# A change to a kernel

A Trainium2 kernel in Tile. Each change is traced through the code before it is run; then its result is given, and at the end why.

## The inputs

From the reference program:

~~~python
D_MODEL = 1024
BATCH = 1
SEQ = 1024
DEPTH = 1
GRID_W = 64
CTX_LEN = 256
ATT_HEADS = 16
ATT_KV_HEADS = 4
ATT_HEAD_DIM = 64
ATT_GROUP = ATT_HEADS // ATT_KV_HEADS
WINDOW = 128
ATT_BLOCK = 128
ROPE_BASE = 10000.0
ATT_SCALE = ATT_HEAD_DIM ** -0.5
ML_HEADS = 4
ML_QK_DIM = 128
ML_V_DIM = 256
ML_CHUNK = 128
D_FF = 2816
CONV_W = 3
EPS = 1e-6
NEG_INF = -1e30
ATT_Q_W = ATT_HEADS * ATT_HEAD_DIM
ATT_KV_W = ATT_KV_HEADS * ATT_HEAD_DIM
ML_QK_W = ML_HEADS * ML_QK_DIM
ML_V_W = ML_HEADS * ML_V_DIM
ML_GATE_W = 2 * 2 * ML_HEADS
IN_SPLITS = (ATT_Q_W, ATT_KV_W, ATT_KV_W, ML_QK_W, ML_QK_W, ML_V_W, ML_V_W, ML_GATE_W, D_MODEL, D_MODEL)
IN_W = ATT_Q_W + 2 * ATT_KV_W + 2 * ML_QK_W + 2 * ML_V_W + ML_GATE_W + 2 * D_MODEL
kernel_name = "hybrid_mlstm_swa_dit_layer"
_drawn_inputs = setup_inputs
def setup_inputs(seed: int = 0) -> dict:
    key = jax.random.key(seed)
    ks = jax.random.split(key, 24)
    f32 = jnp.float32
    def nrm(k, shape, scale):
        return jax.random.normal(k, shape, f32) * scale
    gate_offset = jnp.array([0.0, 3.0], f32).reshape(1, 1, 2, 1)
    return {
        "x": nrm(ks[0], (BATCH, SEQ, D_MODEL), 1.0),
        "c": nrm(ks[1], (BATCH, D_MODEL), 1.0),
        "ctx": nrm(ks[2], (BATCH, CTX_LEN, D_MODEL), 1.0),
        "c_ctx": nrm(ks[3], (D_MODEL,), 1.0),
        "w_mod": nrm(ks[4], (DEPTH, D_MODEL, 6 * D_MODEL), 0.5 * D_MODEL ** -0.5),
        "b_mod": nrm(ks[5], (DEPTH, 6 * D_MODEL), 0.02),
        "norm1_w": 1.0 + nrm(ks[6], (DEPTH, D_MODEL), 0.02),
        "w_in": nrm(ks[7], (DEPTH, D_MODEL, IN_W), D_MODEL ** -0.5),
        "q_norm_w": 1.0 + nrm(ks[8], (DEPTH, ATT_HEAD_DIM), 0.02),
        "k_norm_w": 1.0 + nrm(ks[9], (DEPTH, ATT_HEAD_DIM), 0.02),
        "attn_sink": nrm(ks[10], (DEPTH, ATT_HEADS), 0.5),
        "ml_gate_b": gate_offset + nrm(ks[11], (DEPTH, 2, 2, ML_HEADS), 0.3),
        "ml_norm_w": 1.0 + nrm(ks[12], (DEPTH, ML_V_W), 0.02),
        "w_branch_att": nrm(ks[13], (DEPTH, ATT_Q_W, D_MODEL), ATT_Q_W ** -0.5),
        "w_branch_ml": nrm(ks[14], (DEPTH, ML_V_W, D_MODEL), ML_V_W ** -0.5),
        "w_out": nrm(ks[15], (DEPTH, D_MODEL, D_MODEL), D_MODEL ** -0.5),
        "norm2_w": 1.0 + nrm(ks[16], (DEPTH, D_MODEL), 0.02),
        "w_up": nrm(ks[17], (DEPTH, D_MODEL, 2 * D_FF), D_MODEL ** -0.5),
        "conv_w": nrm(ks[18], (DEPTH, CONV_W, 2 * D_FF), CONV_W ** -0.5),
        "conv_b": nrm(ks[19], (DEPTH, 2 * D_FF), 0.02),
        "w_down": nrm(ks[20], (DEPTH, D_FF, D_MODEL), D_FF ** -0.5),
    }
def setup_inputs(seed=0):
    import zlib
    import numpy as np
    out = dict(_drawn_inputs(seed))
    spreads = {}
    factors = {'ctx': 4.151,
     'b_mod': 2.872,
     'norm1_w': 8.0,
     'q_norm_w': 8.0,
     'k_norm_w': 8.0,
     'attn_sink': 8.0,
     'ml_norm_w': 33.067,
     'norm2_w': 8.0,
     'conv_b': 8.0}
    for name, (base, spread) in spreads.items():
        noise = np.random.default_rng([zlib.crc32(name.encode()), seed]).standard_normal(out[name].shape)
        drawn = base * np.exp(spread * noise) if base else spread * noise
        out[name] = jnp.asarray(drawn.astype(out[name].dtype))
    for name, factor in factors.items():
        out[name] = (out[name] * factor).astype(out[name].dtype)
    return out
~~~

## The kernel

This version passes the check below. Parts that the changes do not touch are left out, as marked.

~~~python
import math
from contextlib import ExitStack
import concourse.bass as bass
import concourse.tile as tile
from concourse import mybir
from concourse._compat import with_exitstack
F32 = mybir.dt.float32
F32R = mybir.dt.float32r
AF = mybir.ActivationFunctionType
ALU = mybir.AluOpType
AX = mybir.AxisListType
PSUM = bass.MemoryType.PSUM
DRAM = bass.MemoryType.DRAM
P = 128
D = 1024
L = 1024
NCTX = 256
NT = NCTX + L
KT = D // P
NB = L // P
NCB = NCTX // P
NBLK = NT // P
HD = 64
NKV = 4
GRP = 4
MLH = 4
DQK = 128
DV = 256
DVA = 258
# ... lines 30 to 35 left out
def copy_act(nc, out, in_, scale=1.0):
    nc.scalar.activation(out, in_, AF.Copy, scale=scale)
def split_from(nc, hi, lo, src, eng="v"):
    copy_act(nc, hi, src)
    (nc.vector if eng == "v" else nc.gpsimd).tensor_tensor(lo, src, hi.bitcast(F32), op=ALU.subtract)
class Weights:
    def __init__(self, nc, tc, ctx, width, bufs, raw_bufs, name):
        self.nc = nc
        self.W = width
        self.name = name
        self.n = 0
        self.rp = ctx.enter_context(tc.tile_pool(name=f"{name}_raw", bufs=raw_bufs, reuse_waits="tile"))
        self.hp = ctx.enter_context(tc.tile_pool(name=f"{name}_h", bufs=bufs, reuse_waits="tile"))
        self.lp = ctx.enter_context(tc.tile_pool(name=f"{name}_l", bufs=bufs, reuse_waits="tile"))
    def pair(self, src, n, mul=None):
# ... lines 51 to 53 left out
        raw = self.rp.tile([P, 2, self.W], F32, tag="raw", name=f"{self.name}r{i}")[:, :, :n]
# ... lines 55 to 58 left out
        lo = self.lp.tile([P, 2, self.W], F32R, tag="l", name=f"{self.name}l{i}")[:, :, :n]
        split_from(nc, h, lo, raw)
        return h, lo
    def load(self, src, n):
        out = []
        for k2 in range(KT // 2):
            h, lo = self.pair(src[:, 2 * k2 : 2 * k2 + 2, :], n)
            for j in range(2):
                out.append((h[:, j], lo[:, j]))
        return out
def mm3(nc, ps, lhs, rhs, ls, rs, start=True, stop=True):
    n = len(lhs)
    for i in range(n):
        lh, ll = lhs[i]
        rh, rl = rhs[i]
        nc.tensor.matmul(ps, lh[:, ls], rh[:, rs], start=start and i == 0, stop=False)
        nc.tensor.matmul(ps, lh[:, ls], rl[:, rs], start=False, stop=False)
        nc.tensor.matmul(ps, ll[:, ls], rh[:, rs], start=False, stop=stop and i == n - 1)
def sl(a, n):
    return slice(a, a + n)
@with_exitstack
def layer_kernel(ctx: ExitStack, tc: tile.TileContext, A: dict, out: bass.AP, dbg=None):
    nc = tc.nc
    dbg = dbg or {}
    cp = ctx.enter_context(tc.tile_pool(name="cp", bufs=1, reuse_waits="tile"))
    dr = ctx.enter_context(tc.tile_pool(name="dr", bufs=1, space=DRAM, reuse_waits="tile"))
    ident = cp.tile([P, P], F32, name="ident")
# ... lines 86 to 88 left out
    attT_d = dr.tile([2, D, L], F32, name="attT_d")
    mlT_d = dr.tile([D, L], F32, name="mlT_d")
    sga_d = dr.tile([D, L], F32, name="sga_d")
    sgm_d = dr.tile([D, L], F32, name="sgm_d")
    vecT = cp.tile([P, 256], F32, name="vecT")
# ... lines 94 to 96 left out
    hp = ph1.enter_context(tc.tile_pool(name="hTp", bufs=1, reuse_waits="tile"))
    hH = [hp.tile([P, L], F32R, name=f"hH{k}") for k in range(KT)]
    hL = [hp.tile([P, L], F32R, name=f"hL{k}") for k in range(KT)]
    hT = list(zip(hH, hL))
    gtile = hp.tile([P, NBLK, 16], F32, name="gtile")
    gb = hp.tile([P, 16], F32, name="gb")
    rq = hp.tile([P, NB, 16], F32, name="rq")
# ... lines 104 to 123 stand in the diff
    mk_d = dr.tile([2, MLH * DQK, L], F32, name="mk_d")
    mkf_d = dr.tile([MLH * DQK, L], F32, name="mkf_d")
# ... lines 126 to 132 stand in the diff
        open_banks()
# ... lines 134 to 145 stand in the diff
        stage_tail(E, st)
    psx.close()
# ... lines 148 to 153 stand in the diff
        wp = st.enter_context(tc.tile_pool(name="stw", bufs=2, reuse_waits="tile"))
        xp = st.enter_context(tc.tile_pool(name="stx", bufs=5, reuse_waits="tile"))
        rows = sp.tile([P, 2, P], F32, name="vrows")
        nc.sync.dma_start(rows, A["vecs"].rearrange("(a p) c -> p a c", p=P))
        pv = tp_tile("pv")
# ... lines 159 to 161 left out
        sil = sp.tile([P, KT, 2], F32, name="sil")
# ... lines 163 to 177 left out
        pm0 = s_tile("pm0")
        pm = [pm0[:2, 0:512], pm0[:2, 512:1024], mm_tile("pm2")[:2], mm_tile("pm3")[:2]]
        xc = []
# ... lines 181 to 187 stand in the diff
                    sil[:, k],
                    w[:, (n % 2) * 512 : (n % 2 + 1) * 512],
                    start=k == 0,
# ... lines 191 to 198 left out
        for k2 in range(KT // 2):
            pt = tp_tile(f"xct{k2}")
            for j in range(2):
                for c in range(NCB):
                    k = 2 * k2 + j
                    nc.tensor.transpose(
# ... lines 205 to 211 stand in the diff
                copy_act(nc, dst, pm[n])
            else:
                nc.vector.tensor_copy(dst, pm[n])
# ... lines 215 to 266 left out
        for c in range(NCB):
# ... lines 268 to 281 left out
            for i, src in enumerate((kk, kl)):
                pt = tp_tile(f"kct{c}_{i}")
# ... lines 284 to 286 left out
                copy_act(nc, kct, pt)
                nc.sync.dma_start(E.kc_d[:, :, i, c * P : (c + 1) * P], kct.bitcast(F32).rearrange("p (h t) -> p h t", h=NKV))
        wvc = wts.load(A["w_vc"], 256)
# ... lines 290 to 299 stand in the diff
            if i % 2 == 0:
                latents(i // 2, xs if i == 0 else [load_norm(NCB + 4 + c) for c in range(4)])
            w = wts.load(A["w_cx"][i], 388)
# ... lines 303 to 325 stand in the diff
    with ExitStack() as st:
        tp = st.enter_context(tc.tile_pool(name="chT", bufs=1, reuse_waits="tile"))
        T = [[tp.tile([P, 1024], F32R, name=f"T{n}{x}{k}") for x in "hl"] for k in range(H) for n in ("13", "42")]
        T13, T42 = T[0::2], T[1::2]
        rawp = st.enter_context(tc.tile_pool(name="chr", bufs=2, reuse_waits="tile"))
        op4p = st.enter_context(tc.tile_pool(name="cho", bufs=8, reuse_waits="tile"))
        op2p = st.enter_context(tc.tile_pool(name="chq", bufs=3, reuse_waits="tile"))
# ... lines 333 to 339 stand in the diff
            return op2p.tile([P, 512], dt, tag="o2", name="c" + name)
        def bank(tag, n):
            return ps.tile([P, 512], F32, tag=tag, name="c" + n)
# ... lines 343 to 349 left out
        U = Units(
# ... lines 351 to 353 left out
        def sums(k):
            top, bot = op4(f"ft{k}", F32), op4(f"fb{k}", F32)
            nc.sync.dma_start(top, E.h_d[k * P : (k + 1) * P])
            nc.sync.dma_start(bot, E.h_d[(k + H) * P : (k + H + 1) * P])
            tt = nc.vector.tensor_tensor
            tt(top[:, t0], top[:, t1], top[:, t0], op=ALU.subtract)
            tt(top[:, t1], bot[:, t1], top[:, t1], op=ALU.subtract)
            tt(bot[:, t1], bot[:, t1], top[:, t0], op=ALU.subtract)
# ... lines 362 to 370 stand in the diff
            return rp.tile([P, 512], F32R, tag="pr", name=name, bufs=4)
        def store_split(src, dst, nm):
            hi, lo = pr(f"{nm}h"), pr(f"{nm}l")
# ... lines 374 to 411 left out
        def done(j, kind, i, us):
# ... lines 413 to 418 left out
            for c, u in enumerate(us):
                c += 2 * i
                r = sl(c * P, P)
                if kind in ("mk", "mq"):
# ... lines 423 to 425 left out
                    d = E.mk_d if kind == "mk" else E.mq_d
                    for t in range(2):
                        ts = sl(t * 512, 512)
# ... lines 429 to 490 stand in the diff
        for r in range(2):
            nc.sync.dma_start(K[r * HD : (r + 1) * HD, :, :L].bitcast(F32), E.k_d[g].rearrange("x i d t -> (i d) x t"))
        nc.sync.dma_start(K[:, :, L:].bitcast(F32), E.kc_d[:, g])
        V = kp.tile([P, NK, P], F32R, tag="V", name=f"V{g}")
# ... lines 495 to 498 left out
        nc.sync.dma_start(q.bitcast(F32), E.q_d[g].rearrange("h x i d t -> (x i d) h t")[:, :, t * 512 : (t + 1) * 512])
    def scores(g, b):
        n = f"{g}_{b}"
# ... lines 502 to 524 stand in the diff
            )
            Ps.append(pm)
        nc.gpsimd.tensor_tensor(st4[:, 8:12], st4[:, 0:4], sink[:, 4 * g : 4 * g + 4], op=ALU.add)
        nc.scalar.activation(st4[:, 8:12], st4[:, 8:12], AF.Exp)
        nc.gpsimd.tensor_tensor(st4[:, 8:12], st4[:, 8:12], st4[:, 4:8], op=ALU.add)
        nc.vector.reciprocal(st4[:, 12:16], st4[:, 8:12])
        for h in range(4):
            nc.gpsimd.tensor_scalar(Ps[h][:, :W], Ps[h][:, :W], st4[:, 12 + h : 13 + h], 1.0, op0=ALU.mult, op1=ALU.mult)
        S3[(g, b)] = (Ps, b0, b1)
# ... lines 534 to 546 stand in the diff
            v = G[g][1][:, vb]
            nc.tensor.matmul(po, v, ph, start=kb == 0, stop=False)
            nc.tensor.matmul(po, v, plo, start=False, stop=kb == nk - 1)
        o2 = wp.tile([P, 512], F32, tag="o2", name=f"o2{n}", bufs=2)
        copy_act(nc, o2, po)
        for i in range(2):
            nc.sync.dma_start(
# ... lines 554 to 584 stand in the diff
            if b == 0:
                load_q(g, 1)
            if b == 4 and g + 1 < NKV:
                load_kv(g + 1)
                load_q(g + 1, 0)
# ... lines 590 to 599 stand in the diff
    mp = st.enter_context(tc.tile_pool(name="ml1", bufs=1, reuse_waits="tile"))
    ml = Ctx()
    zz = mp.tile([P, P], F32, name="zz")
# ... lines 603 to 606 left out
    def gate_math():
        with ExitStack() as sg:
            gp = sg.enter_context(tc.tile_pool(name="gt", bufs=1, reuse_waits="tile"))
# ... lines 610 to 706 left out
    ml.mp, ml.GC, ml.gate_math = mp, GC, gate_math
    return ml
def stage_mlstm(E, st, ml):
    nc, tc, A, ident, expo, hT, dr = E.nc, E.tc, E.A, E.ident, E.expo, E.hT, E.dr
    mm_tile, tp_tile, s_tile, mlT_d, gtile = E.mm_tile, E.tp_tile, E.s_tile, E.mlT_d, E.gtile
# ... lines 712 to 718 stand in the diff
    nc.sync.dma_start(mlmask, A["mlmask"])
    ones2 = mp.tile([P, 4], F32, name="ones2")
    nc.gpsimd.memset(ones2, 0.0)
    nc.gpsimd.memset(ones2[:, 0:1], 1.0)
    def b512(name):
        return wp.tile([P, 512], F32R, tag="b512", name=name, bufs=15)
    H = {}
    def orders(h):
# ... lines 727 to 739 stand in the diff
        nc.sync.dma_start(raw, E.mkf_d[rows])
        kc = kp.tile([P, NCB, DQK], F32, tag="kc", name=f"kc{h}")
        nc.sync.dma_start(kc, E.kx_d[:, :, rows].rearrange("c p d -> p c d"))
        ks, kT = [kc[:, c] for c in range(NCB)], []
        for t in range(2):
            hl = b512(f"kh{h}_{t}"), b512(f"kl{h}_{t}")
# ... lines 746 to 748 left out
            pt = E.tp_tile(f"kT{h}_{t}")
# ... lines 750 to 752 left out
            kb = kp.tile([P, 4, DQK], F32, tag="kb", name=f"kb{h}_{t}", bufs=4)
            copy_act(nc, kb.rearrange("p c d -> p (c d)"), pt)
            ks += [kb[:, c] for c in range(4)]
        H[h].update(k=ks, kT=kT)
    def load_q(h):
        qT = []
        for t in range(2):
            hl = b512(f"qh{h}_{t}"), b512(f"ql{h}_{t}")
            for x in range(2):
                nc.sync.dma_start(hl[x].bitcast(F32), E.mq_d[x, h * DQK : (h + 1) * DQK, t * 512 : (t + 1) * 512])
            qT.append(hl)
        H[h]["qT"] = qT
# ... lines 765 to 780 stand in the diff
        else:
            j = (NCB - 1 - c) if c < NCB else NCB + (NBLK - 1 - c)
        return d * 64 + h * NBLK + j
    def core(h):
# ... lines 785 to 815 left out
        def step(d, i, c, first):
# ... lines 817 to 838 left out
            if i < NBLK - 1:
# ... lines 840 to 853 left out
                if i >= NCB - 1:
                    ch = wp.tile([P, DVA], F32R, tag=f"CH{d}", name=f"CH{nm}", bufs=2)
                    cl = wp.tile([P, DVA], F32R, tag=f"CL{d}", name=f"CL{nm}", bufs=2)
                    split_from(nc, ch, cl, Cs[d])
# ... lines 858 to 863 stand in the diff
                seen.add(c)
        hd["hf"] = hf
    def readout(h):
        hf = H[h]["hf"]
        halves = (1, 0) if h % 2 == 0 else (0, 1)
        for t in halves:
            for c in range(4):
# ... lines 871 to 874 left out
                nc.scalar.activation(junk, x, AF.Square, accum_out=rr[:, 0:1])
                nc.gpsimd.tensor_scalar(rr[:, 0:1], rr[:, 0:1], 1.0 / DV, EPS, op0=ALU.mult, op1=ALU.add)
                nc.gpsimd.tensor_tensor(rr[:, 1:2], rr[:, 0:1], expo[:, 0:1], op=ALU.pow)
# ... lines 878 to 884 stand in the diff
                    nc.tensor.transpose(pt[:, c * P : (c + 1) * P], hf[:, 4 * t + c, v * P : (v + 1) * P], ident)
                nc.vector.scalar_tensor_tensor(
                    o, pt, mlw[:, 2 * h + v : 2 * h + v + 1], o, op0=ALU.mult, op1=ALU.mult
                )
                nc.sync.dma_start(mlT_d[r0 : r0 + P, t * 512 : (t + 1) * 512], o)
    wp = st.enter_context(tc.tile_pool(name="mlw", bufs=2, reuse_waits="tile"))
# ... lines 891 to 901 left out
def stage_tail(E, st):
    nc, tc, A, ident, expo, vecT, dr, out, dbg = E.nc, E.tc, E.A, E.ident, E.expo, E.vecT, E.dr, E.out, E.dbg
    attT_d, mlT_d, sga_d, sgm_d = E.attT_d, E.mlT_d, E.sga_d, E.sgm_d
    mm_tile, tp_tile, s_tile = E.mm_tile, E.tp_tile, E.s_tile
    V_N2, V_BM, V_CB, V_CW = 24, 32, 80, 124
    tp1 = st.enter_context(tc.tile_pool(name="tl1", bufs=1, reuse_waits="tile"))
    sX, sA = ExitStack(), ExitStack()
    rawp = st.enter_context(tc.tile_pool(name="ffr", bufs=2, reuse_waits="tile"))
    op4p = st.enter_context(tc.tile_pool(name="ffo", bufs=10, reuse_waits="tile"))
    op2p = st.enter_context(tc.tile_pool(name="ffq", bufs=4, reuse_waits="tile"))
    xts = [sX.enter_context(tc.tile_pool(name=f"xt{i}", bufs=8, reuse_waits="tile")) for i in range(7)]
# ... lines 913 to 917 left out
    def load_w(src, nm, gate=None):
        out = []
        for k4 in range(2):
            raw = rawp.tile([P, 4, 512], F32, tag="raw", name=f"{nm}r{k4}")
# ... lines 922 to 933 left out
    mp = sM.enter_context(tc.tile_pool(name="tlm", bufs=1, reuse_waits="tile"))
# ... lines 935 to 941 left out
    def load_T(src, nm, pools):
        r = [[], []]
        for t in range(2):
            for k in range(KT):
                raw = op2(f"{nm}r{k}_{t}", F32)
# ... lines 947 to 951 left out
                hl = [x512(f"{nm}{x}{k}_{t}", pool=pools[t][k // 4]) for x in "hl"]
                split_from(nc, hl[0], hl[1], raw)
                r[t].append(hl)
        return r
# ... lines 956 to 971 stand in the diff
                nc.tensor.matmul(ps, ones, rows[:, n * 512 : (n + 1) * 512], start=True, stop=True)
                nc.vector.tensor_tensor(dst[:, n * 512 : (n + 1) * 512], ps, bb[:, n * 512 : (n + 1) * 512], op=ALU.add)
        else:
            ps = mm_tile(f"ms{q}")
            for k in range(KT):
                nc.tensor.matmul(ps[:, k : k + 1], rows[:, k * P : (k + 1) * P], ones[:, 0:1], start=True, stop=True)
            b0 = V_BM + (2 + q) * KT
            nc.vector.tensor_tensor(m2[:, q - 1], ps[:, :KT], vecT[:, b0 : b0 + KT], op=ALU.add)
    aT = load_T([attT_d[0], attT_d[1]], "aT", ((0, 1), (2, 6)))
    for n in range(2):
# ... lines 982 to 988 stand in the diff
                sg = mp.tile([P, 512], F32, tag="sg", name=f"sga{n}_{c}_{t}", bufs=3)
                r0 = n * 512 + c * P
# ... lines 991 to 998 stand in the diff
    yT = [[None] * KT, [None] * KT]
    for n in range(2):
# ... lines 1001 to 1016 left out
    accp = sA.enter_context(tc.tile_pool(name="accp", bufs=8, side="right", reuse_waits="tile"))
    acc = [None] * NB
    for b in (4, 5, 6, 7, 0, 1, 2, 3):
        acc[b] = accp.tile([P, D], F32, tag="a", name=f"acc{b}")
# ... lines 1021 to 1023 left out
        ps = mm_tile(f"op{n}_{b}")
        mm3(nc, ps, yT[b // 4], w, sl((b % 4) * P, P), sl(0, 512))
        half = acc[b][:, n * 512 : (n + 1) * 512]
        nc.vector.tensor_tensor(half, ps, half, op=ALU.add)
# ... lines 1028 to 1036 left out
    def scale(b, dst=None):
        nc.vector.tensor_scalar(acc[b] if dst is None else dst, acc[b], RS[b][:, 3:4], None, op0=ALU.mult)
    H = KT // 2
    B = {}
    homes = dict(b11=5, b21=6, t2=4, t1=0, b22=1, t3=2, t4=3)
    def put(m, k, src, s=slice(0, 512)):
# ... lines 1043 to 1046 left out
        nc.scalar.activation(f, pt, AF.Identity, bias=m2[:, 0, k : k + 1], scale=m2[:, 1, k : k + 1])
# ... lines 1048 to 1060 left out
        pt = tp_tile(f"x2p{g}_{k}")
# ... lines 1062 to 1080 left out
    psc = E.psx_s
    U = Units(
# ... lines 1083 to 1085 left out
    )
    w = load_w(A["w_o"][0], "wo0", g1b[:, 0:512])
    for b in (4, 5, 6, 7, 0, 1, 2, 3):
        project(0, b, w)
    w = load_w(A["w_o"][1], "wo1", g1b[:, 512:1024])
    E.psx_s.close()
    psc = st.enter_context(tc.tile_pool(name="ps_c", bufs=2, space=PSUM, reuse_waits="tile"))
    E.c_tile = lambda n: psc.tile([P, 512], F32, tag="C", name=n)
    for b in range(4):
        project(1, b, w)
        square(b)
    xs = [(x512(f"xna{b}", F32, 4), x512(f"xnb{b}", F32, 4)) for b in range(4)]
    for b in range(4):
# ... lines 1099 to 1141 left out
    E.__dict__.update(xm_d=xm_d, g2b=g2b, sA=sA, sX=sX, x512=x512, rawp=rawp, op4=op4, op2=op2, accp=accp, U=U)
    stage_ffn(E, st)
def product(nc, ps, lhs, rhs, start, stop=True):
# ... lines 1145 to 1147 left out
        nc.tensor.matmul(ps, lh, rh, start=start and i == 0, stop=False, skip_group_check=True)
        nc.tensor.matmul(ps, lh, rl, start=False, stop=False, skip_group_check=True)
        nc.tensor.matmul(ps, ll, rh, start=False, stop=stop and i == n - 1, skip_group_check=True)
class Units:
    def __init__(self, nc, src, raw, op4, op2, bank, out, B):
        self.nc, self.src, self.raw, self.op4, self.op2, self.bank, self.out, self.B = nc, src, raw, op4, op2, bank, out, B
        self.raws, self.R1, self.mid, self.S, self.Q = {}, {}, {}, {}, {}
# ... lines 1155 to 1165 left out
        self.raws[j] = raw = self.raw(f"ur{j}")
# ... lines 1167 to 1181 left out
    def first(self, j):
        self.first_mm(j)
        self.first_ev(j)
    def prep(self, j):
        raw, t = self.raws[j], self.nc.vector.tensor_tensor
# ... lines 1187 to 1190 left out
        self.S[j] = s12
        self.Q[j] = [self.pair(j, "q1", self.op4, s12)]
    def prep2(self, j):
        raw, t = self.raws.pop(j), self.nc.vector.tensor_tensor
# ... lines 1195 to 1220 left out
def stage_ffn(E, st):
    nc, tc, A, vecT, dr, out = E.nc, E.tc, E.A, E.vecT, E.dr, E.out
    xm_d, g2b, U, ur = E.xm_d, E.g2b, E.U, E.accp
# ... lines 1224 to 1250 left out
        raw = rawp.tile([P, 2, D], F32, tag="raw", name=f"dr{t}_{i}")
# ... lines 1252 to 1272 left out
    sA.close()
    NI = NFC // 2
    dx = st.enter_context(tc.tile_pool(name="ffx", bufs=4, side="right", reuse_waits="tile"))
    TAIL = 3
    for t in range(2):
        xm = [dx.tile([P, D], F32, tag="xm", name=f"xm{t}_{c}") for c in range(4)]
        banks = [E.c_tile, E.c_tile, E.tp_tile, E.tp_tile, E.tp_tile, E.mm_tile, E.mm_tile, E.mm_tile]
        ps = [[banks[2 * c + n](f"dn{t}_{c}_{n}") for n in range(2)] for c in range(4)]
        ops = []
        for i in range(NI):
            if t + i > 0:
                fr = dx.tile([P, 2, 512], F32, tag="fr", name=f"fr{t}_{i}", bufs=3)
                ready = operands(t, i, f_tile(fr, t, i), w_tile(t, i), E.x512)
# ... lines 1286 to 1305 left out
def host_arrays(inp):
# ... lines 1307 to 1309 left out
    def pk(w):
        return np.ascontiguousarray(w.reshape(-1, P, w.shape[1]).transpose(1, 0, 2))
# ... lines 1312 to 1320 left out
    wm = f["w_mod"][0]
# ... lines 1322 to 1326 left out
    aq, ak, av = wi[:, 0:1024], wi[:, 1024:1280], wi[:, 1280:1536]
    mq, mk, mv, mo = wi[:, 1536:2048], wi[:, 2048:2560], wi[:, 2560:3584], wi[:, 3584:4608]
    mg, ga, gm = wi[:, 4608:4624], wi[:, 4624:5648], wi[:, 5648:6672]
    a["w_kc"], a["w_vc"] = pk(ak), pk(av)
    cat = lambda *w: pk(np.concatenate(w, axis=1))
    a["w_v"] = cat(av, mg)
    cx = np.concatenate([mk, mv, mg], axis=1)
    a["w_cx"] = np.stack([pk(cx[:, i * 388 : (i + 1) * 388]) for i in range(4)])
# ... lines 1335 to 1341 stand in the diff
    a["w_ba"], a["w_bm"], a["w_o"] = halves(f["w_branch_att"][0]), halves(f["w_branch_ml"][0]), halves(f["w_out"][0])
    wu = f["w_up"][0]
    a["w_up"] = np.stack(
# ... lines 1345 to 1348 left out
    a["qkw"] = np.stack([np.tile(w[0].reshape(2, 32)[i], 4) for w in (f["q_norm_w"], f["k_norm_w"]) for i in range(2)], axis=1)
# ... lines 1350 to 1355 left out
    a["ropeT"] = np.stack([np.tile(r.T, (4, 1)) for r in (np.cos(ang), np.sin(ang))]).astype(np.float32)
    a["blk"] = np.kron(np.eye(4), np.ones((32, 32))).astype(np.float32)
    i = np.arange(P)
# ... lines 1359 to 1366 stand in the diff
    return {k: np.ascontiguousarray(v) for k, v in a.items()}
def kernel(**inputs):
    import numpy as np
# ... lines 1370 to 1373 left out
    A = {
# ... lines 1375 to 1382 left out
~~~

## The check

Each version is built for the chip and then run in the instruction-level simulator with its race detector on. The run must end, and the outputs must be finite and agree with the reference within bounds. A version can fail by a data race, a semaphore race, a deadlock, NaN or inf, wrong values, a read of memory that it has not written, or a refusal by the build. The simulator fills memory that was never written with NaN and refuses most reads of bytes that still belong to an earlier tile. Tile gives a tile its slot at its first write; tiles of one tag take their slots in the order in which the code first writes them, while other ready work may be reordered; a deadlock over slots is found when the kernel is built.

## Change 1, to the kernel above

~~~diff
--- before.py
+++ after.py
@@ -104,20 +104,18 @@
     psx = ExitStack()
     psx_s = ExitStack()
     def open_banks():
-        ps1 = psx.enter_context(tc.tile_pool(name="ps_mm", bufs=3, space=PSUM, reuse_waits="tile"))
+        ps1 = psx.enter_context(tc.tile_pool(name="ps_mm", bufs=2, space=PSUM, reuse_waits="tile"))
         pst = psx.enter_context(tc.tile_pool(name="ps_tp", bufs=3, space=PSUM, reuse_waits="tile"))
         pss = psx_s.enter_context(tc.tile_pool(name="ps_s", bufs=1, space=PSUM, reuse_waits="tile"))
         E.mm_tile = lambda name: ps1.tile([P, 512], F32, tag="mm", name=name)
         E.tp_tile = lambda name: pst.tile([P, 512], F32, tag="tp", name=name)
-        E.s_tile = lambda name: pss.tile([P, 1024], F32, tag="s", name=name)
+        E.s_tile = lambda name: pss.tile([P, 1536], F32, tag="s", name=name)
     kx_d = dr.tile([NCB, P, MLH * DQK], F32, name="kx_d")
-    vx_d = dr.tile([NCB, P, MLH * DV], F32, name="vx_d")
-    m2_d = dr.tile([4, P, D], F32, name="m2_d")
     q_d = dr.tile([NKV, GRP, 2, 2, 32, L], F32, name="q_d")
     k_d = dr.tile([NKV, 2, 2, 32, L], F32, name="k_d")
     kc_d = dr.tile([P, NKV, 2, NCTX], F32, name="kc_d")
     v_d = dr.tile([P, NKV, NCB + NB, P], F32, name="v_d")
-    mv_d = dr.tile([P, NB, MLH * DV], F32, name="mv_d")
+    mv_d = dr.tile([P, 2, NCB + NB, MLH * DV], F32, name="mv_d")
     h_d = dr.tile([D, L], F32, name="h_d")
     mo_d = dr.tile([D, L], F32, name="mo_d")
     mq_d = dr.tile([2, MLH * DQK, L], F32, name="mq_d")
@@ -126,7 +124,7 @@
     E = Ctx()
     E.__dict__.update(
         nc=nc, tc=tc, A=A, ident=ident, expo=expo, vecT=vecT, mods=mods, hT=hT, gtile=gtile, gb=gb, dr=dr, out=out,
-        attT_d=attT_d, psx_s=psx_s, mlT_d=mlT_d, sga_d=sga_d, sgm_d=sgm_d, kx_d=kx_d, vx_d=vx_d, m2_d=m2_d, dbg=dbg,
+        attT_d=attT_d, psx_s=psx_s, mlT_d=mlT_d, sga_d=sga_d, sgm_d=sgm_d, kx_d=kx_d, dbg=dbg,
         h_d=h_d, mo_d=mo_d, mq_d=mq_d, mk_d=mk_d, mkf_d=mkf_d, q_d=q_d, k_d=k_d, kc_d=kc_d, v_d=v_d, mv_d=mv_d, rq=rq,
     )
     with ExitStack() as st:
@@ -134,12 +132,13 @@
         stage_startup(E)
         psx_s.close()
         psx.close()
-    stage_channel(E)
+    sF = stage_channel(E)
     open_banks()
     with ExitStack() as st:
         ml = mlstm_setup(E, st)
         with ExitStack() as sa:
             stage_attention(E, sa, ml)
+        sF.close()
         stage_mlstm(E, st, ml)
     ph1.close()
     with ExitStack() as st:
@@ -148,6 +147,10 @@
 def stage_startup(E):
     nc, tc, A, ident, expo, vecT, mods = E.nc, E.tc, E.A, E.ident, E.expo, E.vecT, E.mods
     mm_tile, tp_tile, s_tile = E.mm_tile, E.tp_tile, E.s_tile
+    E.sVw = ExitStack()
+    vp = E.sVw.enter_context(tc.tile_pool(name="wvp", bufs=1, side="right", reuse_waits="tile"))
+    vw = [vp.tile([P, KT, 272], F32R, name=f"wv{x}") for x in "hl"]
+    E.w_v = [(vw[0][:, k], vw[1][:, k]) for k in range(KT)]
     with ExitStack() as st:
         wts = Weights(nc, tc, st, 400, 5, 2, "w1")
         sp = st.enter_context(tc.tile_pool(name="st1", bufs=1, reuse_waits="tile"))
@@ -181,7 +184,7 @@
         for k in range(KT):
             for n in range(4):
                 if n % 2 == 0:
-                    w = wp.tile([P, 1024], F32, tag="wm", name=f"wm{k}_{n}", bufs=6)
+                    w = wp.tile([P, 1024], F32, tag="wm", name=f"wm{k}_{n}", bufs=5)
                     nc.sync.dma_start(w, A["w_modA"][:, k, n * 512 : n * 512 + 1024])
                 nc.tensor.matmul(
                     pm[n],
@@ -205,7 +208,7 @@
                         pt[:, (2 * j + c) * P : (2 * j + c + 1) * P], xc[c][:, k * P : (k + 1) * P], ident
                     )
             nc.vector.tensor_copy(xcT[:, 2 * k2 : 2 * k2 + 2], pt.rearrange("p (k t) -> p k t", k=2))
-        mrow = [wp.tile([P, 1024], F32, tag="wm", name=f"mrow{i}", bufs=6)[:2] for i in range(2)]
+        mrow = [wp.tile([P, 1024], F32, tag="wm", name=f"mrow{i}", bufs=5)[:2] for i in range(2)]
         for n in range(4):
             dst = mrow[n // 2][:, (n % 2) * 512 : (n % 2 + 1) * 512]
             if n % 2:
@@ -290,10 +293,11 @@
         pvc = both("pvc", wvc, 256)
         def values(ps, b):
             v4 = ps[:, :256].rearrange("p (h d) -> p h d", d=HD)
-            vt = wp.tile([P, NKV, P], F32R, tag="vt", name=f"vt{b}", bufs=2)
+            vt = vp.tile([P, NKV, P], F32R, tag="vt", name=f"vt{b}", bufs=2)
             copy_act(nc, vt[:, :, 0:HD], v4)
             nc.vector.tensor_tensor(vt[:, :, HD:P], v4, vt[:, :, 0:HD].bitcast(F32), op=ALU.subtract)
             nc.sync.dma_start(E.v_d[:, :, b], vt.bitcast(F32))
+        E.values = values
         for c in range(NCB):
             values(pvc[c], c)
         for i in range(4):
@@ -303,23 +307,24 @@
             pcx = both(f"cx{i}_", w, 388)
             for c in range(NCB):
                 ps = pcx[c]
-                kvx = wp.tile([P, 388], F32, tag="kvx", name=f"kvx{i}_{c}", bufs=3)
+                kvx = wp.tile([P, 388], F32, tag="kvx", name=f"kvx{i}_{c}", bufs=2)
                 a, z = i * 388, (i + 1) * 388
                 mk, mv = min(max(512 - a, 0), 388), min(1536 - a, 388)
                 if mk > 0:
                     copy_act(nc, kvx[:, :mk], ps[:, :mk], scale=DQK ** -0.5)
                     nc.sync.dma_start(E.kx_d[c][:, a : a + mk], kvx[:, :mk])
                 if mk < mv:
-                    nc.vector.tensor_copy(kvx[:, mk:mv], ps[:, mk:mv])
-                    nc.sync.dma_start(E.vx_d[c][:, a + mk - 512 : a + mv - 512], kvx[:, mk:mv])
+                    n = mv - mk
+                    hl = [wp.tile([P, 388], F32R, tag=f"vx{x}", name=f"vx{x}{i}_{c}", bufs=1)[:, :n] for x in "hl"]
+                    split_from(nc, *hl, ps[:, mk:mv])
+                    for x in range(2):
+                        nc.sync.dma_start(E.mv_d[:, x, c, a + mk - 512 : a + mv - 512], hl[x].bitcast(F32))
                 if mv < 388:
                     nc.vector.tensor_tensor(E.gtile[:, c], ps[:, mv:388], E.gb, op=ALU.add)
-        w = wts.load(A["w_v"], 272)
-        for b in range(NB):
-            ps = mm_tile(f"pv{b}")
-            mm3(nc, ps[:, :272], E.hT, w, sl(b * P, P), sl(0, 272))
-            nc.vector.tensor_tensor(E.gtile[:, NCB + b], ps[:, 256:272], E.gb, op=ALU.add)
-            values(ps, NCB + b)
+        for k2 in range(KT // 2):
+            raw = wts.rp.tile([P, 2, 400], F32, tag="raw", name=f"wvr{k2}")[:, :, :272]
+            nc.sync.dma_start(raw, A["w_v"][:, 2 * k2 : 2 * k2 + 2])
+            split_from(nc, *[x[:, 2 * k2 : 2 * k2 + 2] for x in vw], raw)
 def stage_channel(E):
     nc, tc, A, hT, vecT, expo, ident = E.nc, E.tc, E.A, E.hT, E.vecT, E.expo, E.ident
     H = KT // 2
@@ -333,7 +338,6 @@
         up = st.enter_context(tc.tile_pool(name="chu", bufs=3, reuse_waits="tile"))
         ps = st.enter_context(tc.tile_pool(name="ps_c", bufs=2, space=PSUM, reuse_waits="tile"))
         s1 = ExitStack()
-        rp = s1.enter_context(tc.tile_pool(name="chp", bufs=1, reuse_waits="tile"))
         def op4(name, dt=F32R):
             return op4p.tile([P, 1024], dt, tag="o4", name="c" + name)
         def op2(name, dt=F32R):
@@ -362,9 +366,6 @@
             tt(bot[:, t0], bot[:, t0], bot[:, t1], op=ALU.subtract)
             split_from(nc, *T42[k], bot)
             split_from(nc, *T13[k], top)
-        cos, sin = rp.tile([P, L], F32, name="cosT"), rp.tile([P, L], F32, name="sinT")
-        blk = rp.tile([P, P], F32, name="blk")
-        qkw = rp.tile([P, 4], F32, name="qkw")
         def pf(name):
             return rp.tile([P, 512], F32, tag="pf", name=name, bufs=4)
         def pr(name):
@@ -429,62 +430,65 @@
                         store_split(u[:, ts], lambda x: d[x, r, ts], f"{kind}{c}{t}")
                 else:
                     nc.scalar.activation(u, u, AF.Sigmoid)
-                    nc.sync.dma_start(dict(mo=E.mo_d, ga=E.sga_d, gm=E.sgm_d)[kind][r], u)
-        M2 = {}
-        def mod2(n):
-            q, k = n // KT, n % KT
-            w = mp.tile([P, 512], F32, tag="wmb", name=f"wmb{n}", bufs=4)
-            nc.sync.dma_start(w, A["w_modB"][q][:, k])
-            if k == 0:
-                M2[q] = mp.tile([P, 512], F32, tag="macc", name=f"macc{q}", bufs=2)
-                nc.vector.tensor_scalar(M2[q], w, sil[:, 0:1], None, op0=ALU.mult)
-            else:
-                nc.vector.scalar_tensor_tensor(M2[q], w, sil[:, k : k + 1], M2[q], op0=ALU.mult, op1=ALU.add)
-            if k == KT - 1:
-                nc.sync.dma_start(E.m2_d[q // 2][:, (q % 2) * 512 : (q % 2 + 1) * 512], M2[q])
+                    nc.sync.dma_start(dict(mo=E.mo_d, ga=E.sga_d)[kind][r], u)
+        def values(b):
+            pv = bank("X", f"pv{b}")
+            mm3(nc, pv[:, :272], hT, E.w_v, sl(b * P, P), sl(0, 272))
+            nc.vector.tensor_tensor(E.gtile[:, NCB + b], pv[:, 256:272], E.gb, op=ALU.add)
+            E.values(pv, NCB + b)
         U.lead(0)
-        sums(0)
         U.lead(1)
-        sums(1)
-        U.first(0)
-        U.first(1)
-        sums(2)
-        sums(3)
+        for k in range(H):
+            sums(k)
+            values(2 * k)
+            values(2 * k + 1)
+        E.sVw.close()
+        rp = s1.enter_context(tc.tile_pool(name="chp", bufs=1, side="right", reuse_waits="tile"))
+        cos, sin = rp.tile([P, L], F32, name="cosT"), rp.tile([P, L], F32, name="sinT")
+        blk = rp.tile([P, P], F32, name="blk")
+        qkw = rp.tile([P, 4], F32, name="qkw")
         nc.sync.dma_start(cos, A["ropeT"][0])
         nc.sync.dma_start(sin, A["ropeT"][1])
         nc.sync.dma_start(blk, A["blk"])
         nc.sync.dma_start(qkw, A["qkw"])
-        NU, NS = len(CH_UNITS), 9
+        U.first(0)
+        U.first(1)
+        sF = ExitStack()
         for j, (kind, i) in enumerate(CH_UNITS):
             if j > 1:
                 U.lead(j)
                 U.first(j)
             done(j, kind, i, U.rest(j))
-            if j == NS - 1:
+            if j == 8:
                 s1.close()
-                mp = st.enter_context(tc.tile_pool(name="chm", bufs=1, reuse_waits="tile"))
-                sil = mp.tile([P, KT], F32, name="sil2")
-                nc.scalar.activation(sil, vecT[:, 0:8], AF.Silu)
-            if j >= NS:
-                for n in range(6 * (j - NS), min(6 * (j - NS + 1), 64)):
-                    mod2(n)
+                E.fw0 = sF.enter_context(tc.tile_pool(name="fw0", bufs=1, side="right", reuse_waits="tile"))
+            if j == len(CH_UNITS) - 3:
+                E.w_f0 = filler_weights(E, E.fw0, 0)
+        return sF
+def filler_weights(E, pool, h):
+    nc = E.nc
+    hi, lo = [pool.tile([P, KT, DV], F32R, tag=x, name=f"wv{x}{h}") for x in "hl"]
+    for k4 in range(2):
+        raw = pool.tile([P, 4, DV], F32, tag="r", name=f"wvr{h}_{k4}")
+        nc.sync.dma_start(raw, E.A["w_mv"][h][:, 4 * k4 : 4 * k4 + 4])
+        split_from(nc, hi[:, 4 * k4 : 4 * k4 + 4], lo[:, 4 * k4 : 4 * k4 + 4], raw)
+    return [(hi[:, k], lo[:, k]) for k in range(KT)]
 CH_UNITS = [
     ("k", 0), ("q", 0), ("mk", 0), ("q", 1), ("mk", 1), ("q", 2), ("mq", 0), ("q", 3), ("mq", 1),
-    *[(m, i) for m in ("mo", "ga", "gm") for i in range(4)],
+    *[(m, i) for m in ("mo", "ga") for i in range(4)],
 ]
 def stage_attention(E, st, ml):
     nc, tc, A, ident, hT = E.nc, E.tc, E.A, E.ident, E.hT
     mm_tile, tp_tile, s_tile, attT_d, rq = E.mm_tile, E.tp_tile, E.s_tile, E.attT_d, E.rq
     NK = NCB + NB
     mk = st.enter_context(tc.tile_pool(name="atm", bufs=1, reuse_waits="tile"))
-    maskA = mk.tile([P, 640], F32, name="maskA")
-    mask7 = mk.tile([P, 512], F32, name="mask7")
+    masks = mk.tile([P, 12 * P], F32, name="masks")
     nsink = mk.tile([P, 16], F32, name="nsink")
     sink = mk.tile([P, 16], F32, name="sink")
     kp = st.enter_context(tc.tile_pool(name="atk", bufs=2, reuse_waits="tile"))
     wp = st.enter_context(tc.tile_pool(name="atw", bufs=2, reuse_waits="tile"))
     pp = st.enter_context(tc.tile_pool(name="atp", bufs=4, reuse_waits="tile"))
-    fw = st.enter_context(tc.tile_pool(name="atf", bufs=2, reuse_waits="tile"))
+    fw = st.enter_context(tc.tile_pool(name="atf", bufs=1, reuse_waits="tile"))
     G, Q, S3, FW = {}, {}, {}, {}
     def load_kv(g):
         K = kp.tile([P, 2, L + NCTX], F32R, tag="K", name=f"K{g}")
@@ -502,23 +506,23 @@
         b0, b1 = max(b - 1, 0), min(b + 2, NB)
         nl = (b1 - b0) * P
         W = nl + NCTX
-        off = 512 - nl
-        mask = maskA[:, 128:640] if b == 0 else (mask7 if b == NB - 1 else maskA)
+        m0 = ((3, 1) if b == 0 else (0, 5) if b == NB - 1 else (7, 5))
         K = G[g][0]
         st4 = wp.tile([P, 16], F32, tag="st", name=f"st{n}", bufs=6)
         Ps = []
         for h in range(4):
-            ps = s_tile(f"s{n}_{h}")
             q = Q[(g, b // 4)][:, h, (b % 4) * P : (b % 4 + 1) * P]
+            lat, cx = (512 - nl, 512) if h % 2 == 0 else (1024, 768)
+            off = min(lat, cx)
             for r in range(2):
-                nc.tensor.matmul(ps[:, off:512], q, K[:, r, b0 * P : b1 * P], start=r == 0, stop=r == 1)
+                nc.tensor.matmul(S[:, lat : lat + nl], q, K[:, r, b0 * P : b1 * P], start=r == 0, stop=r == 1)
             for r in range(2):
-                nc.tensor.matmul(ps[:, 512 : 512 + NCTX], q, K[:, r, L:], start=r == 0, stop=r == 1)
-            pm = pp.tile([P, 640], F32, tag="P", name=f"P{n}_{h}", bufs=12)
+                nc.tensor.matmul(S[:, cx : cx + NCTX], q, K[:, r, L:], start=r == 0, stop=r == 1)
+            pm = pp.tile([P, 640], F32, tag="P", name=f"P{n}_{h}", bufs=10)
             hh = 4 * g + h
             nc.vector.tensor_tensor_reduce(
-                pm[:, :W], ps[:, off : off + W], mask[:, :W], scale=rq[:, b, hh : hh + 1], scalar=nsink[:, hh : hh + 1],
-                op0=ALU.add, op1=ALU.min, accum_out=st4[:, h : h + 1],
+                pm[:, :W], S[:, off : off + W], masks[:, m0[h % 2] * P : m0[h % 2] * P + W], scale=rq[:, b, hh : hh + 1],
+                scalar=nsink[:, hh : hh + 1], op0=ALU.add, op1=ALU.min, accum_out=st4[:, h : h + 1],
             )
             nc.scalar.activation(
                 pm[:, :W], pm[:, :W], AF.Exp, bias=st4[:, h : h + 1], scale=-1.0, accum_out=st4[:, 4 + h : 5 + h]
@@ -534,13 +538,15 @@
     def pv(g, b):
         n = f"{g}_{b}"
         Ps, b0, b1 = S3.pop((g, b))
+        nl = b1 - b0
         blocks = [NCB + i for i in range(b0, b1)] + list(range(NCB))
         nk = len(blocks)
         po = mm_tile(f"po{n}")
         for kb, vb in enumerate(blocks):
             pt = tp_tile(f"pt{n}_{kb}")
             for h in range(4):
-                nc.tensor.transpose(pt[:, h * P : (h + 1) * P], Ps[h][:, kb * P : (kb + 1) * P], ident)
+                o = (kb if h % 2 == 0 else (kb + NCB) % nk) * P
+                nc.tensor.transpose(pt[:, h * P : (h + 1) * P], Ps[h][:, o : o + P], ident)
             ph = pp.tile([P, 512], F32R, tag="ph", name=f"ph{n}_{kb}", bufs=3)
             plo = pp.tile([P, 512], F32R, tag="pl", name=f"pl{n}_{kb}", bufs=3)
             split_from(nc, ph, plo, pt)
@@ -554,31 +560,25 @@
                 attT_d[i, g * 256 : (g + 1) * 256, b * P : (b + 1) * P].rearrange("(h d) t -> d h t", d=HD),
                 o2[i * HD : (i + 1) * HD].rearrange("d (h t) -> d h t", h=4),
             )
-    def filler_w(h):
-        hi, lo = [fw.tile([P, KT, DV], F32R, tag=x, name=f"wv{x}{h}") for x in "hl"]
-        for k4 in range(2):
-            raw = fw.tile([P, 4, DV], F32, tag="r", name=f"wvr{h}_{k4}")
-            nc.sync.dma_start(raw, A["w_mv"][h][:, 4 * k4 : 4 * k4 + 4])
-            split_from(nc, hi[:, 4 * k4 : 4 * k4 + 4], lo[:, 4 * k4 : 4 * k4 + 4], raw)
-        FW[h] = [(hi[:, k], lo[:, k]) for k in range(KT)]
     def filler(n):
         h, b = n // NB, n % NB
         ps = mm_tile(f"kv{n}")
         mm3(nc, ps[:, :DV], hT, FW[h], sl(b * P, P), sl(0, DV))
-        o = fw.tile([P, DV], F32, tag="fo", name=f"fo{n}")
-        copy_act(nc, o, ps[:, :DV])
-        nc.sync.dma_start(E.mv_d[:, b, h * DV : (h + 1) * DV], o)
-        if b == 3 and h + 1 < MLH:
-            filler_w(h + 1)
-    filler_w(0)
+        hl = [fw.tile([P, DV], F32R, tag=f"fo{x}", name=f"fo{x}{n}", bufs=2) for x in "hl"]
+        split_from(nc, *hl, ps[:, :DV])
+        for x in range(2):
+            nc.sync.dma_start(E.mv_d[:, x, NCB + b, h * DV : (h + 1) * DV], hl[x].bitcast(F32))
+        if b == 1 and h + 1 < MLH:
+            FW[h + 1] = filler_weights(E, E.fw0 if h % 2 else fw, h + 1)
+    S = s_tile("S")
+    FW[0] = E.w_f0
     load_kv(0)
     load_q(0, 0)
     nc.sync.dma_start(sink, A["sink"].to_broadcast([P, 16]))
-    nc.sync.dma_start(maskA, A["maskA"])
-    nc.sync.dma_start(mask7, A["mask7"])
+    nc.sync.dma_start(masks, A["masks"])
     nc.gpsimd.tensor_scalar(nsink, sink, -1.0, 1.0, op0=ALU.mult, op1=ALU.mult)
     seq = [(g, b) for g in range(NKV) for b in range(NB)]
-    N = len(seq)
+    N, done = len(seq), 0
     for n in range(N + 2):
         if n < N:
             g, b = seq[n]
@@ -590,10 +590,15 @@
             scores(g, b)
         if 0 <= n - 2 < N:
             pv(*seq[n - 2])
-        if n < N:
-            filler(n)
+        todo = min(2 * n + 2, 8 + max(n - 3, 0) * 20 // 28)
+        while done < todo:
+            filler(done)
+            done += 1
         if n == 2:
             ml.gate_math()
+    while done < 32:
+        filler(done)
+        done += 1
 def mlstm_setup(E, st):
     nc, tc, A, ident, dr, gtile = E.nc, E.tc, E.A, E.ident, E.dr, E.gtile
     tp_tile = E.tp_tile
@@ -712,7 +717,7 @@
     GC = ml.GC
     mp = st.enter_context(tc.tile_pool(name="ml2", bufs=1, reuse_waits="tile"))
     kp = st.enter_context(tc.tile_pool(name="mlk", bufs=2, reuse_waits="tile"))
-    vp = st.enter_context(tc.tile_pool(name="mlv", bufs=14, reuse_waits="tile"))
+    vp = st.enter_context(tc.tile_pool(name="mlv", bufs=5, reuse_waits="tile"))
     mlw = mp.tile([P, 2 * MLH], F32, name="mlw")
     nc.sync.dma_start(mlw, A["ml_norm_w"])
     mlmask = mp.tile([P, 2, P], F32, name="mlmask")
@@ -727,13 +732,6 @@
         f = list(range(NBLK))
         bk = [1, 0] + list(range(NBLK - 1, NCB - 1, -1))
         return [(0, f), (1, bk)] if h % 2 == 0 else [(1, bk), (0, f)]
-    def v_tiles(h, j, src):
-        vh = vp.tile([P, DVA], F32R, tag="VH", name=f"VH{h}_{j}")
-        vl = vp.tile([P, DVA], F32R, tag="VL", name=f"VL{h}_{j}")
-        nc.gpsimd.tensor_copy(vh[:, DV:DVA], ones2[:, 0:2])
-        nc.gpsimd.tensor_copy(vl[:, DV:DVA], ones2[:, 2:4])
-        split_from(nc, vh[:, 0:DV], vl[:, 0:DV], src)
-        return vh, vl
     def load_k(h):
         rows = sl(h * DQK, DQK)
         raw = wp.tile([P, L], F32, tag="qk", name=f"kr{h}", bufs=2)
@@ -765,16 +763,31 @@
     def load_v(h):
         vs = [None] * NBLK
         hs = sl(h * DV, DV)
-        raws = {}
-        for j in orders(h)[0][1]:
-            t = (j - NCB) // 4 if j >= NCB else -1
-            if t not in raws:
-                n = NCB if t < 0 else 4
-                raws[t] = kp.tile([P, 4, DV], F32, tag="vr", name=f"vr{h}_{t}", bufs=3)
-                src = E.vx_d[:, :, hs].rearrange("c p d -> p c d") if t < 0 else E.mv_d[:, 4 * t : 4 * t + 4, hs]
-                nc.sync.dma_start(raws[t][:, :n], src)
-            vs[j] = v_tiles(h, j, raws[t][:, j if t < 0 else (j - NCB) % 4])
+        groups = ((0, NCB), (NCB, NCB + 4), (NCB + 4, NBLK))
+        for a, z in groups if h % 2 == 0 else (groups[0], groups[2], groups[1]):
+            hl = [vp.tile([P, 4, DVA], F32R, tag=f"V{x}", name=f"V{x}{h}_{a}") for x in "HL"]
+            for x in range(2):
+                o = ones2[:, None, 2 * x : 2 * x + 2].to_broadcast([P, z - a, 2])
+                nc.gpsimd.tensor_copy(hl[x][:, : z - a, DV:DVA], o)
+                nc.sync.dma_start(hl[x][:, : z - a, 0:DV].bitcast(F32), E.mv_d[:, x, a:z, hs])
+            for j in range(a, z):
+                vs[j] = hl[0][:, j - a], hl[1][:, j - a]
         H[h] = dict(V=vs)
+    fp = st.enter_context(tc.tile_pool(name="mlf", bufs=2, reuse_waits="tile"))
+    FW = {}
+    def filler(n):
+        c, t = n // 2, n % 2
+        if t == 0:
+            raw = fp.tile([P, KT, P], F32, tag="fr", name=f"fr{c}", bufs=1)
+            nc.sync.dma_start(raw, A["w_gm"][c])
+            hl = [fp.tile([P, KT, P], F32R, tag=f"f{x}", name=f"f{x}{c}") for x in "hl"]
+            split_from(nc, *hl, raw)
+            FW[c] = [(hl[0][:, k], hl[1][:, k]) for k in range(KT)]
+        ps = mm_tile(f"g{n}")
+        mm3(nc, ps, FW[c], hT, sl(0, P), sl(t * 512, 512))
+        o = fp.tile([P, 512], F32, tag="fo", name=f"fo{n}")
+        nc.scalar.activation(o, ps, AF.Sigmoid)
+        nc.sync.dma_start(E.sgm_d[c * P : (c + 1) * P, t * 512 : (t + 1) * 512], o)
     def rowidx(d, h, c):
         if d == 0:
             j = c
@@ -858,6 +871,8 @@
                     CHL[d] = (ch, cl)
         seen = set()
         for i in range(NBLK):
+            if i % 3 == 1 or i == 9:
+                filler(4 * h + (i // 3))
             for d, order in orders(h):
                 c = order[i]
                 step(d, i, c, c not in seen)
@@ -878,7 +893,7 @@
                 nc.gpsimd.tensor_scalar(x, x, rr[:, 1:2], 1.0, op0=ALU.mult, op1=ALU.mult)
             for v in range(2):
                 r0 = h * DV + v * P
-                o = wp.tile([P, 512], F32, tag="mo", name=f"mo{h}_{t}_{v}", bufs=3)
+                o = wp.tile([P, 512], F32, tag="mo", name=f"mo{h}_{t}_{v}", bufs=2)
                 nc.sync.dma_start(o, E.mo_d[r0 : r0 + P, t * 512 : (t + 1) * 512])
                 pt = tp_tile(f"mt{h}_{t}_{v}")
                 for c in range(4):
@@ -956,16 +971,25 @@
     g1b = tp1.tile([P, D], F32, name="g1b")
     g2b = tp1.tile([P, D], F32, name="g2b")
     m2 = tp1.tile([P, 2, KT], F32, name="m2")
-    def mod_load(q):
-        rows = mp.tile([P, D], F32, tag="macc", name=f"macc{q}", bufs=2)
-        nc.sync.dma_start(rows, E.m2_d[q])
-        bb = None
+    sil = tp1.tile([P, KT], F32, name="sil2")
+    nc.scalar.activation(sil, vecT[:, 0:8], AF.Silu)
+    M2 = [None] * 4
+    def mod2(n):
+        q, k = n // (2 * KT), n % (2 * KT) // 2
+        if n % (2 * KT) == 0:
+            M2[q] = mp.tile([P, D], F32, tag="macc", name=f"macc{q}", bufs=2)
+        w = mp.tile([P, 512], F32, tag="wmod", name=f"wmb{n}", bufs=4)
+        nc.sync.dma_start(w, A["w_modB"][2 * q + n % 2][:, k])
+        acc = M2[q][:, (n % 2) * 512 : (n % 2 + 1) * 512]
+        if k == 0:
+            nc.vector.tensor_scalar(acc, w, sil[:, 0:1], None, op0=ALU.mult)
+        else:
+            nc.vector.scalar_tensor_tensor(acc, w, sil[:, k : k + 1], acc, op0=ALU.mult, op1=ALU.add)
+    def mod_row(q):
+        rows = M2[q]
         if q in (0, 3):
             bb = mp.tile([P, D], F32, tag="wmb", name=f"bb{q}", bufs=1)
             nc.sync.dma_start(bb, A["b_modG"][q // 3 : q // 3 + 1].to_broadcast([P, D]))
-        return rows, bb
-    def mod_row(q, rows, bb):
-        if q in (0, 3):
             dst = g1b if q == 0 else g2b
             for n in range(2):
                 ps = mm_tile(f"mg{q}_{n}")
@@ -982,7 +1006,6 @@
         w = load_w(A["w_ba"][n], f"wba{n}")
         for t in range(2):
             q = 2 * n + t
-            mr = mod_load(q)
             for c in range(4):
                 ps = mm_tile(f"ya{n}_{c}_{t}")
                 mm3(nc, ps, w, aT[t], sl(c * P, P), sl(0, 512))
@@ -991,8 +1014,11 @@
                 nc.sync.dma_start(sg, sga_d[r0 : r0 + P, t * 512 : (t + 1) * 512])
                 nc.vector.tensor_tensor(sg, ps, sg, op=ALU.mult)
                 nc.sync.dma_start(y1_d[r0 : r0 + P, t * 512 : (t + 1) * 512], sg)
-                if c == 2:
-                    mod_row(q, *mr)
+                for i in range(4):
+                    mod2(16 * q + 4 * c + i)
+                if c == 0 and q > 0:
+                    mod_row(q - 1)
+    mod_row(3)
     nc.vector.scalar_tensor_tensor(m2[:, 1], m2[:, 1], 1.0, vecT[:, V_N2 : V_N2 + KT], op0=ALU.add, op1=ALU.mult)
     nc.vector.tensor_scalar(m2[:, 1], m2[:, 1], float(D) ** 0.5, None, op0=ALU.mult)
     mT = load_T([mlT_d], "mT", ((3, 4), (5, 6)))
@@ -1335,7 +1361,8 @@
     a["w_mv"] = np.stack([pk(mv[:, h * 256 : (h + 1) * 256]) for h in range(4)])
     rot = lambda w: w.reshape(-1, 4, 2, 32).transpose(0, 2, 1, 3).reshape(-1, 256)
     unit = lambda w, i: w[:, i * 256 : (i + 1) * 256]
-    src = dict(q=aq, k=ak, mk=mk, mq=mq, mo=mo, ga=ga, gm=gm)
+    src = dict(q=aq, k=ak, mk=mk, mq=mq, mo=mo, ga=ga)
+    a["w_gm"] = np.stack([pk(gm[:, c * P : (c + 1) * P]) for c in range(8)])
     a["w_ch"] = np.stack([pk(rot(unit(src[m], i)) if m in "qk" else unit(src[m], i)) for m, i in CH_UNITS])
     def halves(w):
         return np.stack([pk(w[:, :512]), pk(w[:, 512:])])
@@ -1359,8 +1386,7 @@
     prev = np.where(i[None, :] >= i[:, None], 0.0, NEG)
     nxt = np.where(i[None, :] <= i[:, None], 0.0, NEG)
     z = np.zeros((P, P))
-    a["maskA"] = np.concatenate([prev, z, nxt, z, z], axis=1).astype(np.float32)
-    a["mask7"] = np.concatenate([prev, z, z, z], axis=1).astype(np.float32)
+    a["masks"] = np.concatenate([prev, z, z, z, nxt, z, z, prev, z, nxt, z, z], axis=1).astype(np.float32)
     fw = np.where(i[:, None] <= i[None, :], 0.0, NEG)
     bw = np.where(i[:, None] >= i[None, :], 0.0, NEG)
     a["mlmask"] = np.stack([fw, bw], axis=1).astype(np.float32)
~~~

### Trace

**Step 1. Hunks in order.**
- `open_banks`: pool `ps_mm` goes from 3 to 2 slots; the `s` tile goes from 1024 to 1536 fp32 columns. `vx_d` and `m2_d` go; `mv_d` becomes `[P, 2, 10, 1024]`.
- Main body: `sF` comes from `stage_channel` and closes before `stage_mlstm`.
- Startup: right-side pool `wvp` holds `vw` and `vt`; `wm` has 5 slots, `kvx` 2; context values are stored split; latent values move out.
- Channel: `values(b)` on bank tag `X`; `rp` opens later on the right; `gm` units and `mod2` leave; pool `fw0` opens.
- Attention: one PSUM tile `S`, table `masks`, tag `P` with 10 slots, re-paced fillers.
- mLSTM: `V` tiles by group, filler for `sgm_d`, `mo` with 2 slots.
- Tail: modulation rows computed in place.
- Host: `w_gm`, `masks`.

**Step 2. PSUM total.** A bank is 2 KiB per partition, 512 fp32. Before: 3 + 3 + 2 = 8 banks. After: 2 + 3 + 3 = 8. The opening fits. The cost is one `mm` slot, so each place that holds several `mm` tiles at once has to be counted.

**Step 3. `mm` in startup.** `pm = [pm0[:2, 0:512], pm0[:2, 512:1024], mm_tile("pm2")[:2], mm_tile("pm3")[:2]]` holds two `mm` tiles across the whole k loop. Two slots serve two tiles. `pvc[0]`, `pvc[1]` are read by `values(pvc[c], c)` before the `cx` pairs begin; the body of `both` is left out, so its bank choice stays unread.

**Step 4. `mm` in attention.** `po{n}` is one tile; `kv{n}` is one tile, finished by its `split_from` within `filler`. Each is written and drained without needing a third. This closes at `split_from(nc, *hl, ps[:, :DV])` and `copy_act(nc, o2, po)`.

**Step 5. `mm` in the tail and the feed-forward stage.** Is `ps_mm` reopened before the tail? `open_banks()` is called once after `stage_channel`, and `psx.close()` follows `stage_tail(E, st)`. So the tail runs with two `mm` slots. `E.psx_s.close()` frees three banks, and `ps_c` with `bufs=2` takes two; one bank then belongs to no pool printed.

`stage_ffn` has `banks = [E.c_tile, E.c_tile, E.tp_tile, E.tp_tile, E.tp_tile, E.mm_tile, E.mm_tile, E.mm_tile]` and `ps = [[banks[2 * c + n](f"dn{t}_{c}_{n}") for n in range(2)] for c in range(4)]`. For t = 0: `dn0_0_0`, `dn0_0_1` on tag C (2 slots); `dn0_1_0`, `dn0_1_1`, `dn0_2_0` on tp (3 slots); `dn0_2_1`, `dn0_3_0`, `dn0_3_1` on mm, where there are now 2 slots. Three tiles, two slots.

Is that a wait or a cycle? A slot is given at first write, so `dn0_3_1` waits at its first matmul for the release of `dn0_2_1`. That release needs all of its accumulation over `for i in range(NI)` and its reader. `ps` is built outside that loop, so all eight are accumulators over i.

**Step 6. Can reordering save it?** For `dn0_2_1` to finish first, later chunks' operands must be produced while the i = 0 operands stay held for `dn0_3_1`. The loop allocates `fr` from `dx` with `bufs=3`, one per trip with t + i > 0, and its operands come from bounded rings such as `E.x512`. `D_FF` of 2816 in chunks of 128 is 22, so if `NFC` counts those, NI is 11. The rings would have to hold every trip at once. The exact order of the matmuls (lines 1286 to 1305) is left out, and `TAIL = 3` suggests that the last trips are grouped by bank; a fully bank-by-bank order is the only escape, and eight simultaneous banks would then serve no purpose. The finding: the third `mm` tile waits on a tile that cannot finish before it.

**Step 7. Attention scores.** Middle b, nl = 384. Even h: latents at 128..512 in bank 0, context at 512..768 in bank 1; read 128..768. Odd h: context 768..1024 in bank 1, latents 1024..1408 in bank 2; read 768..1408. No matmul crosses a bank. Bank 1 is shared: the Trainium skill's PSUM page says a `first_mm` write clears bits over the bank but not data, and the even group has finished by PE order, so its values stay. A VectorE read against the odd write in bank 1 is a same-bank pair within one tensor, which Tile serializes.

**Step 8. Masks and the second product.** The table is prev, z, z, z, nxt, z, z, prev, z, nxt, z, z. Start 7 gives prev, z, nxt, z, z; start 5 gives z, z, prev, z, nxt. For b = 0, start 3 gives z, nxt, z, z and start 1 gives z, z, z, nxt. For b = 7, 0 gives prev, z, z, z and 5 gives z, z, prev, z. All match. `(kb + NCB) % nk` with nk = 5: kb 0 reads block 2, kb 3 reads block 0, kb 4 reads block 1. Correct.

**Step 9. Filler weights.** `FW[0]` and `FW[2]` use `fw0`, `FW[1]` and `FW[3]` use `fw`. `FW[2]` is written after filler 9, when fillers 0 to 7 are already issued. At n = 33 todo is 29; the closing loop runs 29 to 31. `mv_d` entries 0, 1 come from startup and 2 to 9 from here, before `load_v`.

**Step 10. mLSTM and modulation.** Triggers i = 1, 4, 7, 9 give 4h + 0..3, so 16 fillers write all of `sgm_d` before the tail. `load_v` needs 3 of 5 slots per head. `mod2` runs to 16·3 + 15 = 63; `macc` row q + 1 is first written after `mod_row(q - 1)`, so two slots suffice.

**Step 11. Right-side pools.** `wvp` closes at `E.sVw.close()` after `values(7)`, then `chp` opens and closes at j == 8, then `fw0`. The nesting holds. Tag `X` in the channel stage depends on unseen lines, and the SBUF total cannot be formed.

**Step 12. Weighing.** The attention layout, masks and fillers hold. The shortage of step 5 comes from unchanged code wanting three live `mm` tiles from a pool cut to two; it holds on any schedule with bounded operand rings, and a slot deadlock is found at build. The forecast is a deadlock, with an unseen space refusal the lesser possibility.

Verdict before the run: it deadlocks (chance of passing: 6 in 100).

### Result

The version deadlocked.

~~~text
DeadlockException: Deadlock detected!
Tile dn0_3_1_16887 (needed by I-16909, InstMatmult from kernel.py::1174) is waiting for a slot of tag 'mm' of pool 'ps_mm' (bufs=2); all of that tag's slots are held by dn0_2_1_16885, dn0_3_0_16886.
Tile dwh00_6_1_17334 (needed by I-17340, InstActivation from kernel.py::37) is waiting for a slot of tag 'x' of pool 'xt1' (bufs=8); all of that tag's slots are held by dfh0_2_0_17016, dfh0_6_1_17332, dfl0_2_0_17017, dfl0_6_1_17333, dwh10_1_1_16956, dwh10_6_0_17324, dwl10_1_1_16957, dwl10_6_0_17325.
Tile fr0_9_17500 (needed by I-17501, InstDMACopy from kernel.py::1274) is waiting for a slot of tag 'fr' of pool 'ffx' (bufs=3); all of that tag's slots are held by fr0_6_17316, fr0_7_17392, fr0_8_17472.
Tile xm1_0_17732 (needed by I-18304, InstDMACopy from kernel.py::1314) is waiting for a slot of tag 'xm' of pool 'ffx' (bufs=4); all of that tag's slots are held by xm0_0_16876, xm0_1_16877, xm0_2_16878, xm0_3_16879.
Tile dfh0_6_0_17320 (needed by I-17326, InstActivation from kernel.py::37) is waiting for a slot of tag 'x' of pool 'xt0' (bufs=8); all of that tag's slots are held by dfh0_1_0_16940, dfh0_1_1_16952, dfl0_1_0_16941, dfl0_1_1_16953, dwh10_1_0_16944, dwh10_5_1_17260, dwl10_1_0_16945, dwl10_5_1_17261.
Tile dr0_8_17474 (needed by I-17475, InstDMACopy from kernel.py::1278) is waiting for a slot of tag 'raw' of pool 'ffr' (bufs=2); all of that tag's slots are held by dr0_6_17318, dr0_7_17394.
Tile dwh00_7_0_17398 (needed by I-17404, InstActivation from kernel.py::37) is waiting for a slot of tag 'x' of pool 'xt2' (bufs=8); all of that tag's slots are held by dfh0_2_1_17028, dfh0_7_0_17396, dfl0_2_1_17029, dfl0_7_0_17397, dwh10_2_0_17020, dwh10_2_1_17032, dwl10_2_0_17021, dwl10_2_1_17033.
[cut]
~~~

## Trying a fix

Step 5 found this. The message's `dn0_3_1` waits on tag `mm`, whose two slots `dn0_2_1` and `dn0_3_0` hold. The third bank must come from the three freed by `E.psx_s.close()`, of which `ps_c` takes only two; attention keeps its wider `S`.

~~~diff
--- before.py
+++ after.py
@@ -1116,5 +1116,5 @@
     w = load_w(A["w_o"][1], "wo1", g1b[:, 512:1024])
     E.psx_s.close()
-    psc = st.enter_context(tc.tile_pool(name="ps_c", bufs=2, space=PSUM, reuse_waits="tile"))
+    psc = st.enter_context(tc.tile_pool(name="ps_c", bufs=3, space=PSUM, reuse_waits="tile"))
     E.c_tile = lambda n: psc.tile([P, 512], F32, tag="C", name=n)
     for b in range(4):
@@ -1303,5 +1303,5 @@
     for t in range(2):
         xm = [dx.tile([P, D], F32, tag="xm", name=f"xm{t}_{c}") for c in range(4)]
-        banks = [E.c_tile, E.c_tile, E.tp_tile, E.tp_tile, E.tp_tile, E.mm_tile, E.mm_tile, E.mm_tile]
+        banks = [E.c_tile, E.c_tile, E.c_tile, E.tp_tile, E.tp_tile, E.tp_tile, E.mm_tile, E.mm_tile]
         ps = [[banks[2 * c + n](f"dn{t}_{c}_{n}") for n in range(2)] for c in range(4)]
         ops = []
~~~

The eight accumulators become three on C, three on tp and two on mm, each count equal to its slots. PSUM in the tail is 3 + 3 + 2 = 8 banks, exactly full once `ps_s` has closed. At t = 1 each tag asks for as many tiles as t = 0 released. The remaining risk is a fault that the deadlock hid, in the simulator's races or values, or a left-out user of tag C; the printed layouts traced clean, so passing is likely. Chance of passing: 85 in 100.

The patched version passed the check.

The run confirms that three C, three tp and two mm slots carry the eight accumulators, and that no second fault lay behind the deadlock in the check; it shows nothing about the left-out matmul order, and the patched version was not run on a chip. The patch cures the fault with no added ordering and gives up no part of the change.

## Why change 1 failed

The rule that decides the case is the check's own: a tile takes its slot at its first write, and a deadlock over slots is found when the kernel is built. An accumulator that stays live across `for i in range(NI)` therefore needs a slot of its own. Before the change, `ps_mm` with `bufs=3` gave each of the three `E.mm_tile` entries in `banks` one.

On a chip. The build stops while the instructions are being ordered, so no program exists and nothing reaches a chip.

The trace in hindsight. Step 5 decided it: "Three tiles, two slots" names the tiles of the message, and the bank it left without a pool is the one the patch uses. Step 6 gave the reason for the cycle, but rested on left-out matmul order and a guess that NI is 11; the message shows tiles of trips 6 to 9 queued behind the wait, and prints neither the order nor NI. Steps 3 and 11 rest on left-out lines too: the body of `both`, and tag `X` in the channel stage. The trace did not count tag `P`, where `scores(g, b)` ahead of `pv(*seq[n - 2])` asks for twelve tiles from 10 slots. That is a wait and no cycle, since `pv` of the earlier block does not need the new scores; the patched version keeps that order and passed.

To carry over. When a change cuts the slots of a PSUM pool, count in every later stage that still draws on it how many tiles of that tag must be live at once, such as accumulators held across a loop, including stages the diff does not touch.
